# A change to a kernel

A Trainium2 kernel in raw Bass. Each change is traced through the code before it is run; then its result is given, and at the end why.

## The inputs

From the reference program:

~~~python
D_MODEL = 1024
BATCH = 1
SEQ = 256
DEPTH = 1
HEAD_DIM = 64
MIX_WIDTH = D_MODEL
ATT_HEADS = 8
GDN_HEADS = 8
ATT_WIDTH = ATT_HEADS * HEAD_DIM
GDN_WIDTH = GDN_HEADS * HEAD_DIM
MOBA_BLOCK = 256
MOBA_TOPK = 3
MOBA_QCHUNK = 32
GDN_CHUNK = 64
CONV_WIDTH = 4
D_FF = 4 * D_MODEL
REL_BUCKETS = 32
REL_MAX_EXACT = 16
REL_MAX_DIST = 128
EPS = 1e-6
IN_SIZES = [ATT_WIDTH, ATT_WIDTH, ATT_WIDTH, 3 * GDN_WIDTH, GDN_WIDTH, GDN_HEADS, GDN_HEADS]
IN_COLS = sum(IN_SIZES)
CONV_WIDTH_2 = D_MODEL
CONV_K = 3
RET_HEADS = 4
RET_QK_DIM = D_MODEL // RET_HEADS
RET_V_DIM = 2 * RET_QK_DIM
RET_QK = RET_HEADS * RET_QK_DIM
RET_V = RET_HEADS * RET_V_DIM
CHUNK = 128
ROPE_BASE = 10000.0
D_FF_2 = -(-8 * D_MODEL // (3 * 256)) * 256
IN_SIZES_2 = (CONV_WIDTH_2, CONV_WIDTH_2, CONV_WIDTH_2, RET_QK, RET_QK, RET_V, RET_V, D_MODEL, D_MODEL)
N_IN = sum(IN_SIZES_2)
_drawn_inputs = setup_inputs
def setup_inputs(seed=0):
    out = dict(first_inputs(seed))
    for name, value in second_inputs(seed + 1).items():
        if name != "x":
            out[name + "_2"] = value
    return out
def setup_inputs(seed=0):
    import zlib
    import numpy as np
    out = dict(_drawn_inputs(seed))
    spreads = {}
    factors = {'g_ret_2': 6.306, 'g_ffn_2': 3.732}
    for name, (base, spread) in spreads.items():
        noise = np.random.default_rng([zlib.crc32(name.encode()), seed]).standard_normal(out[name].shape)
        drawn = base * np.exp(spread * noise) if base else spread * noise
        out[name] = __import__('jax').numpy.asarray(drawn.astype(out[name].dtype))
    for name, factor in factors.items():
        out[name] = (out[name] * factor).astype(out[name].dtype)
    return out
~~~

## The kernel

This version passes the check below. Parts that the changes do not touch are left out, as marked.

~~~python
import math
from contextlib import ExitStack
import numpy as np
import concourse.bass as bass
from concourse import mybir
F32 = mybir.dt.float32
FR = mybir.dt.float32r
ALU = mybir.AluOpType
ACT = mybir.ActivationFunctionType
AXX = mybir.AxisListType.X
EPS = 1e-6
S = 256
D = 1024
RR = 3
HR = 4
AHEAD = 2
U = 2048
NEG = -1e30
def buckets():
    d = np.arange(256)
# ... lines 21 to 27 stand in the diff
def level_mask(s):
    i = np.arange(128)[:, None]
    j = np.arange(128)[None, :]
    low = (i // (2 * s) == j // (2 * s)) & (i // s % 2 == 1) & (j // s % 2 == 0)
    return (low | (i == j)).astype(np.float32)
def table_gdn():
# ... lines 34 to 36 left out
    parts = [(i <= j).astype(np.float32), -(i < j).astype(np.float32), np.ones((128, 128), np.float32),
# ... lines 38 to 61 left out
def table_dist():
    m = np.arange(128)[:, None, None] + 128 * np.arange(2)[None, :, None]
    n = np.arange(256)[None, None, :]
    a = np.maximum(n - m, 0).astype(np.float32).reshape(128, 512)
# ... lines 66 to 73 stand in the diff
    u += [("A", "w_out", 2 * k) for k in range(4)]
# ... lines 75 to 104 left out
PLAN = plan()
# ... lines 106 to 111 left out
NSM = _at
class Line:
    def __init__(self, sem):
        self.sem, self.at, self.strict = sem, {}, False
    def begin(self, e):
        self.e, self.n, self.met, self.arrivals = e, 0, {}, {}
    def tick(self, *names):
        self.n += 1
        for name in names:
            self.at[name] = self.n
        return 1
    def mark(self, name):
        self.at[name] = self.n
    def wait_ge(self, by, name):
        value = by.at[name] if self.strict else by.at.get(name, 1)
        if value and self.met.get(by, 0) < value:
            self.met[by] = value
            self.e.wait_ge(by.sem, value)
    def wait_dma(self, sem, value=16):
        if self.arrivals.get(sem, 0) < value:
            self.arrivals[sem] = value
            self.e.wait_ge(sem, value)
# ... lines 134 to 138 left out
def bc(a, n):
    return a.unsqueeze(2).broadcast_to([128, a.shape[1], n])
def rep(a, m):
    return a.unsqueeze(1).broadcast_to([128, m, a.shape[1]])
# ... lines 143 to 146 left out
def halves(a):
    return a.rearrange("p (a s) -> p a s", a=2)
# ... lines 149 to 160 left out
def memory(nc, top):
    M = Memory()
    def sb(stack, name, shape, dt=F32):
        return stack.enter_context(nc.sbuf_tensor("t_" + name, shape, dt))
    M.banks = top.enter_context(nc.psum_tensor("banks", [128, 8, 512], F32))
    M.bank = [M.banks[:, i, :] for i in range(8)]
    M.raw = sb(top, "raw", [128, RR, U])
    M.wh = sb(top, "wh", [128, HR, U], FR)
    M.wl = sb(top, "wl", [128, HR, U], FR)
    M.hx = sb(top, "hx", [128, 8, 2, S], FR)
    M.hh, M.hl = M.hx[:, :, 0, :], M.hx[:, :, 1, :]
    M.x = sb(top, "x", [128, 2, D])
    M.xt = sb(top, "xt", [128, 2, D])
    M.ident = sb(top, "ident", [128, 128])
    M.small = sb(top, "small", [128, 256])
    st = M.st = sb(top, "st", [128, 128])
    M.half = sb(top, "half", [128, 128])
    hold = sb(top, "hold", [128, 2048])
    M.wbc = hold[:, 0:1024]
    M.rest = M.wbc.rearrange("p (i n) -> p i n", i=2)
    M.junk, M.junk2 = hold[:, 1024:1536], hold[:, 1536:2048]
    M.ms, M.mp, M.part, M.xpart = st[:, 0:2], st[:, 2:4], st[:, 4:8], st[:, 8:12]
    M.lg, M.sp = st[:, 16:24], st[:, 24:32]
    M.mv, M.rs = st[:, 40:44].rearrange("p (n w) -> p n w", w=2), st[:, 44:46]
    with ExitStack() as p1:
        cin = M.cin = sb(p1, "cin", [128, 12, S + 3])
# ... lines 187 to 189 left out
        M.dU = sb(p1, "dU", [128, 16, 128])
        M.AT = hold[:].rearrange("p (s n) -> p s n", n=128)
        tab = M.tab = sb(p1, "tab", [128, 10, 128])
        gs = M.gs = sb(p1, "gs", [128, 256])
        M.rbc = sb(p1, "rbc", [128, S])[:]
# ... lines 195 to 201 stand in the diff
        M.nearby = M.xt[:].rearrange("p t (s n) -> p (t s) n", n=128)
        M.XT = M.xt[:, 0, :].rearrange("p (s n) -> p s n", n=64)
        fold = tab[:, 7:10, :].rearrange("p a n -> p (a n)")
        M.levels = [fold[:, 64 * l:64 * l + 64] for l in range(len(LEVELS))]
        M.same64, M.eye64 = fold[:, 192:256], fold[:, 256:320]
        M.kT = cout1[:, 0:1024].rearrange("p (j s) -> p j s", j=4)
        M.kq = cout1[:, 1024:3072].rearrange("p (j c w n) -> p j c w n", j=4, c=2, w=2)
        M.kd = tm[:, 0, 0:512]
        M.triu, M.nstrict, M.ones, M.near, M.same, delta, M.cap = (tab[:, i, :] for i in range(7))
        M.delta = delta[:, 0:BASE]
        M.ab = M.dU[:, 0:2, :].rearrange("p a n -> p (a n)")
# ... lines 213 to 218 stand in the diff
        M.pr = M.ng8[:, 256:384].rearrange("p (s i) -> p s i", i=BASE)
        M.co = M.sq[:, 1024:2048]
        M.Ug = [heads(kb[:, g, :]) for g in range(2)]
        M.zt = cout1[:, 0:1024].rearrange("p (c n) -> p c n", c=2)
        M.vn, M.S1 = tm[:, 1, 0:512], tm[:, 1, 512:768]
        M.o_all = M.sq[:, 0:1024].rearrange("p (c n) -> p c n", c=2)
        M.qs, M.r1 = M.sq[:, 1024:1536], M.sq[:, 1536:2048]
        M.osq = kb[:].rearrange("p c n -> p (c n)")
        with ExitStack() as pa:
# ... lines 228 to 230 left out
            M.P = sb(pa, "P", [128, 2, 384])
            M.PT = sb(pa, "PT", [128, 2, 384])
            M.T = sb(pa, "T", [128, 2, 384])
            M.oh, M.ng = M.PT[0:32, 0, :], M.PT[0:8, 1, :]
# ... lines 235 to 240 stand in the diff
        M.tail = sb(p2, "tail", [128, 2, 512])
        M.rl = sb(p2, "rl", [128, 2, 512])
        M.sqb = sb(p2, "sqb", [128, 2, 512])
        M.mh = sb(p2, "mh", [128, 6, S], FR)
        M.ml = sb(p2, "ml", [128, 6, S], FR)
    with ExitStack() as p3:
        M.ya = sb(p3, "ya", [128, 2, D])
        M.Dm = sb(p3, "Dm", [128, 4, 512])
        M.vv = sb(p3, "vv", [128, 2, 512])
# ... lines 250 to 257 left out
            M.rope = sb(pc, "rope", [128, 2, S])
            M.ra = sb(pc, "ra", [128, 2, 2, 512])
            M.dist = M.ra[:, 0, :, :]
        M.gt = sb(p3, "gt", [128, 4, S])
        M.rt = sb(p3, "rt", [128, 2, 512])
        M.ry = sb(p3, "ry", [128, 4, S])
        M.rh = sb(p3, "rh", [128, 4, S], FR)
        M.rlo = sb(p3, "rlo", [128, 4, S], FR)
        M.sg = sb(p3, "sg", [128, 2, 2, 512])
        M.gh = sb(p3, "gh", [128, 8, S], FR)
        M.gl_ = sb(p3, "gl_", [128, 8, S], FR)
        M.bn = sb(p3, "bn", [128, 2, 8])
    with ExitStack() as p4:
        M.gl = sb(p4, "gl", [128, 2, 512])
        M.gsum = sb(p4, "gsum", [128, 2, 512])
        M.usum = sb(p4, "usum", [128, 2, 512])
        M.gtail = sb(p4, "gtail", [128, 2, 512])
        M.utail = sb(p4, "utail", [128, 2, 512])
        M.fh = sb(p4, "fh", [128, 4, S], FR)
        M.fl = sb(p4, "fl", [128, 4, S], FR)
    return M
def build(nc, A, out):
    with ExitStack() as top:
        M = memory(nc, top)
        PE, AC, DV, PO = (Line(top.enter_context(nc.semaphore(n + "_done"))) for n in ("pe", "act", "dve", "pool"))
# ... lines 283 to 290 stand in the diff
        bank, st, gs, tab, ident = M.bank, M.st, M.gs, M.tab, M.ident
        acc = [[0, 1], [2, 3]]
        TAPS = [("tap", a, 3) for a in range(8)]
        def par(name):
            a, w = SM[name]
            return M.small[:, a:a + w]
        def tensor(e):
            q = PE
            q.begin(e)
            free, turn, unit = [None] * 8, [0], [0]
            def take(tile, b=None):
                if b is None:
                    b = 4 + turn[0] % 4
                    turn[0] += 1
                at[tile] = b
                return b
            def opened(b):
                if free[b]:
                    q.wait_ge(*free[b])
            def drain(b, by, name):
                free[b] = (by, name)
            def next_unit():
                i = unit[0]
                unit[0] += 1
                return i
            def all_of(by, name):
                return lambda k: q.wait_ge(by, name)
# ... lines 318 to 354 stand in the diff
                    turn[0] += turn[0] % 2
                b, i = take(tile, pair), next_unit()
                if pair is None:
                    take((tile, 1))
                assert PLAN[i][0] == "B" and b % 2 == 0, (i, PLAN[i], tile)
                h = i % HR
                q.wait_ge(DV, ("lo", i))
# ... lines 362 to 375 left out
                        m.then_inc(q.sem, q.tick(tile, ("unit", i)))
# ... lines 377 to 403 left out
                                m.then_inc(q.sem, q.tick((name, t), *[("unit", i)] * t))
# ... lines 405 to 428 left out
                        m.then_inc(q.sem, q.tick((name, t, c), *[("unit", i0 + 1)] * (t * c)))
                    elif kk == 1 and n == 2 and c == 1:
                        m.then_inc(q.sem, q.tick(*[("unit", i0)] * t))
# ... lines 432 to 439 left out
            def constants(n):
                q.wait_ge(PO, "half")
                for i in range(n):
                    e.matmul(bank[3][:, 0:128], M.half[:], M.half[:], start=True, stop=True)
            def between(g, drains):
# ... lines 445 to 447 left out
                for t in range(2):
# ... lines 449 to 456 left out
                        drain(b, DV, ("xl", g, t, tiles_of(p)[1]))
                    bo = take(("first", g, t))
                    opened(bo)
                    for k in range(8):
                        q.wait_ge(DV, ("lo", i0 + k // 4))
                        for n, (a, w) in enumerate(((0, 0), (0, 1), (1, 0))):
                            q.wait_ge(DV, ("xl", g, t, k))
# ... lines 464 to 466 left out
                            if n == 2 and k == 3:
                                m.then_inc(q.sem, q.tick(*[("unit", i0)] * t))
# ... lines 469 to 487 stand in the diff
                q.wait_dma(LD["onehot"])
                q.wait_dma(LD["rbT"])
# ... lines 490 to 496 stand in the diff
                    q.wait_ge(PO, ("rstd", "in", t))
                    m = e.matmul(bank[b][:, t * 128:t * 128 + 128], M.ms[:, t:t + 1].broadcast_to([128, 128]), ident[:],
                                 start=True, stop=True)
# ... lines 500 to 512 stand in the diff
                    opened(b)
# ... lines 514 to 517 left out
                    drain(b, AC, ("sq" if w < 2 else "tm", w, c))
# ... lines 519 to 528 stand in the diff
                    q.wait_ge(DV, "graw")
# ... lines 530 to 536 stand in the diff
                        for i in range(4):
# ... lines 538 to 540 left out
# ... lines 541 to 547 stand in the diff
                    b = take(("kT", c, w))
                    opened(b)
                    q.wait_ge(DV, name)
                    for a in range(4):
# ... lines 552 to 558 stand in the diff
                for b in bs:
                    opened(b)
# ... lines 561 to 566 left out
                             stop=True).then_inc(q.sem, q.tick(("S", 2 * p + w)))
# ... lines 568 to 589 left out
            for g in range(0, 8, 2):
# ... lines 591 to 595 left out
                for i in range(2):
                    for w, b in enumerate(bs):
# ... lines 598 to 603 left out
                        if i == 1:
# ... lines 605 to 612 stand in the diff
# ... lines 613 to 642 left out
                    m.then_inc(q.sem, q.tick(("U", l, g)))
# ... lines 644 to 897 left out
                    drain(b, DV, ("xl", "ffn", t, tiles_of(p)[1]))
# ... lines 899 to 930 left out
                        m.then_inc(q.sem, q.tick((tile, 0), ("unit", i)))
# ... lines 932 to 947 left out
        def scalar(e):
            q = AC
            q.begin(e)
            done, unit = [0], [0]
            def hi(upto):
                while done[0] < min(upto + 1, len(PLAN)):
# ... lines 954 to 981 stand in the diff
# ... lines 982 to 985 left out
            def norm_half(g, t, c):
                q.wait_ge(DV, ("add", g, t, c))
                square_of(M.x[:, t, cols(c)], M.xpart[:, 2 * t + c:2 * t + c + 1], ("xsq", g, t, c))
            def scale_x(g, t):
                q.wait_ge(PO, ("rstd", g, t))
                e.activation(M.xt[:, t, cols(1)], M.x[:, t, cols(1)], ACT.Copy,
                             scale=M.ms[:, t:t + 1]).then_inc(q.sem, q.tick(("xn", g, t, 1)))
# ... lines 993 to 998 left out
                             scale=w[:, k:k + 1]).then_inc(q.sem, q.tick(("xh", g, t, k)))
            def between(g, w, taken, dst):
# ... lines 1001 to 1018 left out
                for t in range(2):
                    q.wait_ge(PE, ("first", g, t))
                    e.copy(dst[:, t, :], bank[at["first", g, t]][:]).then_inc(q.sem, q.tick(taken(t)))
                    if t == 0:
                        hi(unit[0] + 3)
# ... lines 1024 to 1052 stand in the diff
                o = M.cout[:, 2 * u:2 * u + 2, :]
                e.activation(o, o, ACT.Silu).then_inc(q.sem, q.tick(("silu", u)))
            def token_major(w):
                for c in range(2):
                    b = at["tm", w, c]
                    q.wait_ge(PE, ("tm", w, c))
                    e.copy(M.tm[:, c, w * 512:w * 512 + 512], bank[b][:]).then_inc(q.sem, q.tick(("tm", w, c)))
# ... lines 1060 to 1065 left out
            for u in range(6):
# ... lines 1067 to 1079 left out
                if u in BY_VECTOR:
                    by = DV
                else:
                    by = PO
                    q.wait_ge(PE, ("conv", u))
                    e.copy(M.cin[:, 2 * u:2 * u + 2, 3:], halves(bank[at["conv", u]][:])).then_inc(
                        q.sem, q.tick(("cq", u)))
                if u > 2:
                    if u == 3:
# ... lines 1089 to 1101 stand in the diff
                    e.activation(M.kdx, M.kdx, ACT.Exp).then_inc(q.sem, q.tick("kdx"))
                elif u == 5:
                    silu_of(5)
            def qk(u):
                next_unit()
                q.wait_ge(PE, ("qk", u))
                e.activation((M.qT, M.kTa)[u // 2][:, 2 * (u % 2):2 * (u % 2) + 2, :], halves(bank[at["qk", u]][:]),
                             ACT.Copy, scale=(0.125, 1.0)[u // 2]).then_inc(q.sem, q.tick(("qk", u)))
# ... lines 1110 to 1380 left out
        def vector(e):
            q = DV
            q.begin(e)
            done, unit = [0], [0]
            def lo(upto):
                while done[0] < min(upto + 1, len(PLAN)):
# ... lines 1387 to 1411 stand in the diff
                if op1 is None:
                    return e.tensor_scalar(o, a, s1, None, op0).then_inc(q.sem, q.tick(*names))
                return e.tensor_scalar(o, a, s1, s2, op0, op1).then_inc(q.sem, q.tick(*names))
            def stt(o, a, s, b, op0, op1, *names):
                return e.scalar_tensor_tensor(out=o, in0=a, scalar=s, in1=b, op0=op0,
                                              op1=op1).then_inc(q.sem, q.tick(*names))
# ... lines 1418 to 1449 left out
            def between(g, w, arrived):
# ... lines 1451 to 1462 left out
                trailing_of_x(g, 0, range(5, 8), w)
# ... lines 1464 to 1481 stand in the diff
                    q.wait_ge(q, ("xsq", "in", 0, 0))
                e.scalar_tensor_tensor(out=M.junk2, in0=M.x[:, t, cols(0)], scalar=1.0 / 1024, in1=M.x[:, t, cols(0)],
                                       op0=ALU.mult, op1=ALU.mult, accum_out=M.xpart[:, 2 * t:2 * t + 1]).then_inc(
# ... lines 1485 to 1524 stand in the diff
                    q.wait_ge(AC, "eb1")
                    ts(M.eb1, M.eb1, 1.0, None, ALU.add, None, "eb2")
# ... lines 1527 to 1531 left out
                    q.wait_ge(AC, "ea")
# ... lines 1533 to 1538 stand in the diff
                    e.tensor_reduce(M.rn, heads(M.sq), AXX, ALU.add).then_inc(q.sem, q.tick("rn0"))
# ... lines 1540 to 1560 stand in the diff
# ... lines 1561 to 1565 left out
            q.wait_ge(PO, "rn")
# ... lines 1567 to 1671 left out
            for which, dst in enumerate((M.r1, M.qs)):
# ... lines 1673 to 1676 left out
                if which == 0:
                    q.wait_ge(q, ("onto", 0, 1))
                    q.wait_ge(PO, ("vb", 1))
                    tt(M.r1, M.tm[:, 1, 1024:1536], M.r1, ALU.subtract, "r1")
            next_unit()
            def gated_norm(c):
                o, so = M.o_all[:, c, :], M.so[:, c * 8:c * 8 + 8]
                q.wait_ge(AC, ("osq", c))
                e.tensor_reduce(so, heads(M.osq[:, c * 512:c * 512 + 512]), AXX, ALU.add).then_inc(
                    q.sem, q.tick(("so0", c)))
# ... lines 1687 to 1693 stand in the diff
                tt(heads(o), heads(o), bc(so, 64), ALU.mult, ("on", c))
                q.wait_ge(q, ("on", c))
                q.wait_ge(PO, ("zw", 1))
# ... lines 1697 to 1707 left out
# ... lines 1708 to 1714 stand in the diff
# ... lines 1715 to 1961 left out
        def gpsimd(e):
            q = PO
            q.begin(e)
            def tt(o, a, b, op, *names):
                return e.tensor_tensor(o, a, b, op).then_inc(q.sem, q.tick(*names))
# ... lines 1967 to 1972 left out
            def load_T(h):
                skew, dst = A["skew"], M.Ts[h % 4]
                q.wait_dma(LD["skew"])
                if h >= 4:
                    q.wait_ge(DV, ("P", h - 4))
                e.dma_start(dst[:, 128:384], bass.AP(skew.tensor, h * 128 * 384 + 127,
                                                     [[383, 128], [1, 256]])).then_inc(LD[f"T{h}"], 16)
                e.dma_start(dst[:, 0:128], bass.AP(skew.tensor, h * 128 * 384 + 255,
                                                   [[383, 128], [1, 128]])).then_inc(LD[f"T{h}"], 16)
            e.memset(M.half[:], -0.5).then_inc(q.sem, q.tick("half"))
            e.memset(M.cin[:, :, 0:3], 0.0).then_inc(q.sem, q.tick("pad"))
# ... lines 1984 to 2004 stand in the diff
                tt(o, o, rep(M.rbc, 2), ALU.mult, ("qs", u))
# ... lines 2006 to 2074 left out
        def sync(e):
# ... lines 2076 to 2078 left out
            def weights(i):
# ... lines 2080 to 2110 stand in the diff
                    q.wait_ge(by, ("out", t))
# ... lines 2112 to 2123 left out
def kernel(**inputs):
# ... lines 2125 to 2127 left out
    W = np.empty((len(PLAN), 128, U), np.float32)
    for i, u in enumerate(PLAN):
# ... lines 2130 to 2138 stand in the diff
            W[i] = w[128 * u[2]:128 * u[2] + 256, :].reshape(2, 128, 1024).transpose(1, 0, 2).reshape(128, U)
    small = np.empty((128, NSM), np.float32)
# ... lines 2141 to 2146 left out
    put("conv2", g["w_conv_2"][0].reshape(3, 8, 128).transpose(2, 1, 0).reshape(128, 24))
    for name, key in (("A_log", "A_log"), ("dt_bias", "dt_bias"), ("dec_f", "dec_f_2"), ("dec_b", "dec_b_2"),
# ... lines 2149 to 2158 stand in the diff
        "post_mlp": np.ascontiguousarray(g["post_mlp_norm"][0]),
        "g_final": np.ascontiguousarray(g["g_final_2"]),
    }
    nc = bacc.Bacc("TRN2", target_bir_lowering=False, num_devices=1)
    A = {n: nc.dram_tensor("in_" + n, a.shape, F32, kind="ExternalInput").ap() for n, a in arrays.items()}
# ... lines 2164 to 2169 left out
~~~

## The check

Each version is built for the chip and then run in the instruction-level simulator with its race detector on. The run must end, and the outputs must be finite and agree with the reference within bounds. A version can fail by a data race, a semaphore race, a deadlock, NaN or inf, wrong values, a read of memory that it has not written, or a refusal by the build. The simulator fills memory that was never written with NaN and refuses most reads of bytes that still belong to an earlier tile.

## Change 1, to the kernel above

~~~diff
--- before.py
+++ after.py
@@ -21,7 +21,7 @@
     large = 16 + (np.log(np.maximum(d, 1).astype(np.float32) / np.float32(16))
                   / np.float32(math.log(128 / 16)) * np.float32(16)).astype(np.int32)
     return np.where(d < 16, d, np.minimum(large, 31))
-SPLIT = 4
+PIECES = {0: 4, 1: 4, 2: 2, 3: 2}
 BY_VECTOR = (0, 5)
 BASE = 8
 LEVELS = (8, 16, 32)
@@ -66,8 +66,7 @@
     b = np.maximum(m - n, 0).astype(np.float32).reshape(128, 512)
     return np.ascontiguousarray(np.concatenate([a, b], 1))
 def plan():
-    u = [("Z", "w_in", 3472)]
-    u += [("B", "w_in", 1536 + 256 * i) for i in range(6)]
+    u = [("B", "w_in", 1536 + 256 * i) for i in range(6)]
     u += [("C", "w_in", 3072, k) for k in (0, 4)]
     u += [("B", "w_in", 256 * i) for i in range(4)]
     u += [("C", "w_in", 1024, k) for k in (0, 4)]
@@ -195,7 +194,7 @@
         cin1 = cin[:].rearrange("p a b -> p (a b)")
         cout1 = cout[:].rearrange("p a s -> p (a s)")
         M.ng8 = kb[:, 0, 0:384]
-        M.xT = cout1[:, 0:8 + 8 * S]
+        M.xT = cout1[:, 0:8 * S]
         M.X = cin1[:, 0:1024].rearrange("p (s n) -> p s n", s=16)
         M.sq = cin1[:, 0:2048]
         M.zz = cin1[:, 2048:3072].rearrange("p (t n) -> p t n", t=2)
@@ -213,6 +212,7 @@
         M.sa, M.eb = (gs[:, i:i + 16].rearrange("p (c h) -> p c h", c=2) for i in (0, 16))
         M.sa1, M.eb1, M.sn = gs[:, 0:16], gs[:, 16:32], gs[:, 32:48]
         M.ea, M.beta, M.graw, M.gcum = gs[:, 48:56], gs[:, 56:72], gs[:, 72:88], gs[:, 88:104]
+        M.fold = gs[:, 208:224]
         M.eg, M.kdx, M.rn, M.so = gs[:, 104:120], gs[:, 120:136], gs[:, 136:168], gs[:, 176:192]
         M.ab_ = M.ng8[:, 0:128].rearrange("p (s i) -> p s i", i=BASE)
         M.xc = M.ng8[:, 128:256].rearrange("p (s i) -> p s i", i=BASE)
@@ -235,6 +235,7 @@
             M.rb, M.rrow = M.va[0:32, 0, 0:8], M.va[0:8, 1, 0:384]
             def four(own, other):
                 return [own[:, 0, :], own[:, 1, :], other[:, 0:384], other[:, 384:768]]
+            M.wab = M.P[:, 0, 0:256]
             M.Ps, M.PTs, M.Ts = four(M.P, cin1[:, 1024:1792]), four(M.PT, cout1[:, 0:768]), four(M.T, M.xt[:, 1, :])
     with ExitStack() as p2:
         M.up = sb(p2, "up", [128, 2, 512])
@@ -283,8 +284,8 @@
         raw_in = [top.enter_context(nc.semaphore(f"raw_in{i}")) for i in range(RR)]
         LD = {n: top.enter_context(nc.semaphore("in_" + n)) for n in (
             "x0", "x1", "small", "ident", "tab", "onehot", "neg", "rbT", "scr", "skew", "post_mix", "post_mlp",
-            "dist", "rope", "g_final", "xTa", "xTb", *(f"T{h}" for h in range(8)),
-            *(f"W{i}a" for i in range(SPLIT)))}
+            "dist", "rope", "g_final", "pre", "wab", *(f"T{h}" for h in range(8)), *(f"xT{p}" for p in range(4)),
+            *(f"W{i}_{p}" for i, n in PIECES.items() for p in range(n - 1)))}
         s_out = top.enter_context(nc.semaphore("out_written"))
         at = {}
         H, W = (M.hh, M.hl), (M.wh, M.wl)
@@ -318,37 +319,37 @@
             def transpose(o, i):
                 q.wait_dma(LD["ident"])
                 return e.transpose(o, i, ident[:])
-            def b_unit(tile, arrived, by, name, kind="B", to=None, mid=None, halved=False):
-                b, i = take(tile, to), next_unit()
-                assert PLAN[i][0] == kind, (i, PLAN[i], tile)
+            def b_unit(tile, by, name, mid=None):
+                b, i = take(tile), next_unit()
+                assert PLAN[i][0] == "B", (i, PLAN[i], tile)
                 h = i % HR
-                nt = 1 if kind == "Z" else 2
-                q.wait_ge(*((AC, ("hi", i, 0)) if halved else (DV, ("lo", i))))
+                q.wait_ge(DV, ("lo", i))
                 opened(b)
-                def steps(ks, ns):
-                    return [(c, k, n) for k in ks for c in range(nt) for n in ns]
-                if halved:
-                    order = steps(range(4), (0, 1)) + steps(range(4), (2,)) + steps(range(4, 8), range(3))
-                else:
-                    order = [(c, k, n) for c in range(nt) for k in range(8) for n in range(3)]
+                order = [(c, k, n) for c in range(2) for k in range(8) for n in range(3)]
                 for n_, (c, k, n) in enumerate(order):
-                    if halved and n_ == 8 * nt:
-                        q.wait_ge(DV, ("lo", i, 0))
-                    elif halved and n_ == 12 * nt:
-                        q.wait_ge(DV, ("lo", i))
-                    arrived(k)
                     w, a = ((0, 0), (0, 1), (1, 0))[n]
-                    if halved:
-                        first, last = n_ == 0, n_ == len(order) - 1
-                    else:
-                        first, last = k == 0 and n == 0, k == 7 and n == 2
-                    m = e.matmul(bank[b][:, c * S:c * S + S],
-                                 W[w][:, h, k * 128 * nt + c * 128:k * 128 * nt + c * 128 + 128],
-                                 H[a][:, k, :], start=first, stop=last, skip_group_check=halved)
-                    if n_ == len(order) - 1:
-                        m.then_inc(q.sem, q.tick(tile, ("unit", i)))
+                    m = e.matmul(bank[b][:, c * S:c * S + S], W[w][:, h, k * 256 + c * 128:k * 256 + c * 128 + 128],
+                                 H[a][:, k, :], start=k == 0 and n == 0, stop=k == 7 and n == 2)
                     if mid and n_ == 23:
                         mid()
+                m.then_inc(q.sem, q.tick(tile, ("unit", i)))
+                drain(b, by, name)
+            def pieced_unit(tile, by, name, mid=None):
+                b, i = take(tile), next_unit()
+                assert PLAN[i][0] == "B" and i in PIECES, (i, PLAN[i], tile)
+                h, per = i % HR, 8 // PIECES[i]
+                opened(b)
+                order = [(p, n, k, c) for p in range(PIECES[i]) for n in range(3)
+                         for k in range(p * per, p * per + per) for c in range(2)]
+                for n_, (p, n, k, c) in enumerate(order):
+                    q.wait_ge(*((DV, ("lo", i, p)) if n == 2 else (AC, ("hi", i, p))))
+                    q.wait_ge(*((DV, ("xl", "in", k)) if n == 1 else (AC, ("xh", "in", k))))
+                    w, a = ((0, 0), (0, 1), (1, 0))[n]
+                    m = e.matmul(bank[b][:, c * S:c * S + S], W[w][:, h, k * 256 + c * 128:k * 256 + c * 128 + 128],
+                                 H[a][:, k, :], start=n_ == 0, stop=n_ == len(order) - 1, skip_group_check=True)
+                    if mid and n_ == 23:
+                        mid()
+                m.then_inc(q.sem, q.tick(tile, ("unit", i)))
                 drain(b, by, name)
             def wide_unit(tile, arrived, by, name, mid=None, pair=None):
                 if pair is None:
@@ -469,19 +470,19 @@
                             elif n == 2 and k == 7:
                                 m.then_inc(q.sem, q.tick(("first", g, t), *[("unit", i0 + 1)] * t))
                     drain(bo, *drains[t])
-            constants(9)
             x_in = lambda k: q.wait_ge(DV, ("xl", "in", k))
-            b, i = take("ab", 1), next_unit()
-            opened(b)
-            steps = [(k, n) for n in range(3) for k in range(4)] + [(k, n) for n in (0, 2, 1) for k in range(4, 8)]
-            for k, n in steps:
-                q.wait_ge(*((DV, ("lo", i, k // 4)) if n == 2 else (AC, ("hi", i, k // 4))))
-                q.wait_ge(*((DV, ("xl", "in", k)) if n == 1 else (AC, ("xh", "in", k))))
-                w, a = ((0, 0), (0, 1), (1, 0))[n]
-                m = e.matmul(bank[b][:, 0:S], W[w][:, i % HR, k * 128:k * 128 + 128], H[a][:, k, :],
-                             start=(k, n) == steps[0], stop=(k, n) == steps[-1])
-            m.then_inc(q.sem, q.tick("ab", ("unit", i)))
-            drain(b, AC, "ab")
+            def gates_unit():
+                b = take("ab", 1)
+                opened(b)
+                q.wait_ge(PO, "wab")
+                for kk in range(2):
+                    for g in range(4):
+                        k = 2 * g + kk
+                        q.wait_dma(LD[f"xT{k // 2}"])
+                        m = e.matmul(bank[b][32 * g:32 * g + 32, 0:S], M.wab[:, k * 32:k * 32 + 32],
+                                     M.xT[:, k * S:k * S + S], start=kk == 0, stop=kk == 1, skip_group_check=True)
+                m.then_inc(q.sem, q.tick("ab"))
+                drain(b, AC, "ab")
             def bias_row():
                 b = take("bias", 0)
                 opened(b)
@@ -490,7 +491,7 @@
                 e.matmul(bank[b][0:8, 0:384], M.rb, M.oh, start=True, stop=True).then_inc(q.sem, q.tick("bias"))
                 drain(b, DV, "row")
             def roots():
-                b = take("roots")
+                b = take("roots", 3)
                 opened(b)
                 q.wait_dma(LD["ident"])
                 for t in range(2):
@@ -500,13 +501,15 @@
                 m.then_inc(q.sem, q.tick("roots"))
                 drain(b, AC, "rbc")
             def gates():
-                b = take("gates")
+                b = take("gates", 2)
                 opened(b)
                 q.wait_ge(AC, "ab")
-                transpose(bank[b][:, 0:128], M.ab[:, 0:128])
-                transpose(bank[b][:, 128:256], M.ab[:, 128:256]).then_inc(q.sem, q.tick("gates"))
+                q.wait_ge(DV, "fold")
+                for c in range(2):
+                    m = e.matmul(bank[b][:, c * 16:c * 16 + 16], M.ab[:, c * 128:c * 128 + 128], M.fold, start=True,
+                                 stop=True)
+                m.then_inc(q.sem, q.tick("gates"))
                 drain(b, DV, "eb")
-                bias_row()
             def token_major(w):
                 for c in range(2):
                     b = take(("tm", w, c), 2 * w + c if w < 2 else None)
@@ -519,10 +522,17 @@
             def queries_and_keys():
                 token_major(0)
                 token_major(1)
+            constants(8)
             for u in range(6):
-                b_unit(("conv", u), x_in, *((DV, ("cin", u)) if u in BY_VECTOR else (AC, ("cq", u))), halved=u < 3,
-                       mid=gates if u == 0 else roots if u == 1 else queries_and_keys if u == 5 else None)
-                if u == 2:
+                at_unit = pieced_unit if u < 4 else b_unit
+                at_unit(("conv", u), *((DV, ("cin", u, 1)) if u in BY_VECTOR else (AC, ("cq", u))),
+                        mid=bias_row if u == 2 else queries_and_keys if u == 5 else None)
+                if u == 0:
+                    gates_unit()
+                elif u == 1:
+                    gates()
+                    roots()
+                elif u == 3:
                     b = take("sums")
                     opened(b)
                     q.wait_dma(LD["tab"])
@@ -530,7 +540,6 @@
                     e.matmul(bank[b][:, 0:16], M.triu, M.graw, start=True, stop=True)
                     e.matmul(bank[b][:, 16:32], M.ones, M.graw, start=True, stop=True).then_inc(q.sem, q.tick("sums"))
                     drain(b, DV, "kdx0")
-                elif u == 3:
                     for g in range(4):
                         b = take(("decay", g), g)
                         opened(b)
@@ -541,7 +550,7 @@
                         m.then_inc(q.sem, q.tick(("decay", g)))
                         drain(b, DV, ("dU", g))
             c_block("z", x_in, [(AC, ("zz", t)) for t in range(2)], lambda: token_major(2))
-            b_unit(("qk", 0), x_in, AC, ("qk", 0))
+            b_unit(("qk", 0), AC, ("qk", 0))
             for c in range(2):
                 for w, (src, name) in enumerate(((M.tm[:, c, 512:1024], ("nk", c)), (M.kb[:, c, :], ("kb", c)),
                                                  (M.tm[:, c, 0:512], ("nq", c)))):
@@ -552,7 +561,7 @@
                         m = transpose(bank[b][:, a * 128:a * 128 + 128], src[:, a * 128:a * 128 + 128])
                     m.then_inc(q.sem, q.tick(("kT", c, w)))
                     drain(b, AC, ("kT", c, w))
-            b_unit(("qk", 1), x_in, AC, ("qk", 1))
+            b_unit(("qk", 1), AC, ("qk", 1))
             def att_scores(p):
                 bs = [take(("S", 2 * p + w)) for w in range(2)]
                 q.wait_ge(PO, ("qs", 2 + p // 2))
@@ -605,8 +614,8 @@
                             m.then_inc(q.sem, q.tick(("KQ", g + w)))
                 for w, b in enumerate(bs):
                     drain(b, DV, ("dq", g + w))
-            b_unit(("qk", 2), x_in, AC, ("qk", 2))
-            b_unit(("qk", 3), x_in, AC, ("qk", 3))
+            b_unit(("qk", 2), AC, ("qk", 2))
+            b_unit(("qk", 3), AC, ("qk", 3))
             q.wait_ge(DV, "spread")
             for i in range(2):
                 opened(i)
@@ -954,28 +963,27 @@
                     i = done[0]
                     done[0] += 1
                     r, h = i % RR, i % HR
-                    n = 1024 if PLAN[i][0] == "Z" else U
                     q.wait_dma(raw_in[r], 16 * (i // RR + 1))
                     if i >= HR:
                         q.wait_ge(PE, ("unit", i - HR))
-                    e.copy(M.wh[:, h, 0:n], M.raw[:, r, 0:n]).then_inc(q.sem, q.tick(("hi", i)))
+                    e.copy(M.wh[:, h, :], M.raw[:, r, :]).then_inc(q.sem, q.tick(("hi", i)))
             def next_unit():
                 hi(unit[0] + AHEAD)
                 unit[0] += 1
-            def hi_half(p, n=U):
-                i, n = done[0], n // 2
-                done[0] += p
-                if i < SPLIT and p == 0:
-                    q.wait_dma(LD[f"W{i}a"])
+            def hi_piece(p, parts):
+                i, n = done[0], U // parts
+                done[0] += p == parts - 1
+                if p < PIECES.get(i, 1) - 1:
+                    q.wait_dma(LD[f"W{i}_{p}"])
                 else:
                     q.wait_dma(raw_in[i % RR], 16 * (i // RR + 1))
                 if i >= HR:
                     q.wait_ge(PE, ("unit", i - HR))
-                e.copy(M.wh[:, i % HR, p * n:p * n + n],
-                       M.raw[:, i % RR, p * n:p * n + n]).then_inc(q.sem, q.tick(("hi", i, p), *[("hi", i)] * p))
+                e.copy(M.wh[:, i % HR, p * n:p * n + n], M.raw[:, i % RR, p * n:p * n + n]).then_inc(
+                    q.sem, q.tick(("hi", i, p), *[("hi", i)] * (p == parts - 1)))
             def hi_halves():
-                hi_half(0)
-                hi_half(1)
+                hi_piece(0, 2)
+                hi_piece(1, 2)
             def square_of(a, o, name):
                 q.wait_ge(q, "junk")
                 e.activation(M.junk, a, ACT.Square, scale=1.0 / 32, accum_out=o).then_inc(q.sem, q.tick(name, "junk"))
@@ -1024,29 +1032,25 @@
                         unit[0] += 2
             def leading_of_tokens(*ks):
                 for k in ks:
-                    q.wait_dma(LD["xTa"])
-                    if k >= 4:
-                        q.wait_dma(LD["xTb"])
-                    e.activation(M.hh[:, k, :], M.xT[:, 8 + k * S:8 + k * S + S], ACT.Copy,
-                                 scale=M.xT[:, k:k + 1]).then_inc(q.sem, q.tick(("xh", "in", k)))
-            leading_of_tokens(0, 1)
-            hi_half(0, 1024)
-            leading_of_tokens(2, 3, 4, 5)
-            hi_half(1, 1024)
-            leading_of_tokens(6, 7)
-            hi_halves()
+                    q.wait_dma(LD["pre"])
+                    q.wait_dma(LD[f"xT{k // 2}"])
+                    e.activation(M.hh[:, k, :], M.xT[:, k * S:k * S + S], ACT.Copy,
+                                 scale=par("pre_mix")[:, k:k + 1]).then_inc(q.sem, q.tick(("xh", "in", k)))
+            e.dma_start(M.small[:, 0:8], A["small"][:, 0:8]).then_inc(LD["pre"], 16)
+            for p in range(4):
+                leading_of_tokens(2 * p, 2 * p + 1)
+                hi_piece(p, 4)
+            for p in range(4):
+                hi_piece(p, 4)
             q.wait_ge(PE, "ab")
             e.copy(M.ab, bank[at["ab"]][:, 0:S]).then_inc(q.sem, q.tick("ab"))
-            hi_half(0)
             for t in range(2):
                 q.wait_dma(LD[f"x{t}"])
                 square_of(M.x[:, t, cols(1)], M.xpart[:, 2 * t + 1:2 * t + 2], ("xsq", "in", t, 1))
-            hi_half(1)
-            hi_half(0)
+            hi_halves()
             q.wait_ge(PE, "roots")
             e.copy(M.rbc, bank[at["roots"]][:, 0:S]).then_inc(q.sem, q.tick("rbc"))
-            hi_half(1)
-            unit[0] += 1
+            hi_halves()
             cw = par("conv1").rearrange("p (a k) -> p a k", k=4)
             def silu_of(u):
                 q.wait_ge(DV, ("tap", 2 * u + 1, 3))
@@ -1089,13 +1093,13 @@
                         silu_of(0)
                         silu_of(1)
                     silu_of(u - 1)
-                q.wait_ge(by, ("cin", u))
                 q.wait_ge(PO, "pad")
                 for i in range(2):
                     a = 2 * u + i
+                    q.wait_ge(by, ("cin", u, i))
                     e.activation(M.cout[:, a, :], M.cin[:, a, 0:S], ACT.Copy,
                                  scale=cw[:, a, 0:1]).then_inc(q.sem, q.tick(("tap", a, 0)))
-                if u == 2:
+                if u == 3:
                     q.wait_ge(DV, "gc")
                     e.activation(M.eg, M.gcum, ACT.Exp).then_inc(q.sem, q.tick("eg"))
                     q.wait_ge(DV, "kdx0")
@@ -1387,25 +1391,24 @@
                     i = done[0]
                     done[0] += 1
                     r, h = i % RR, i % HR
-                    n = 1024 if PLAN[i][0] == "Z" else U
                     q.wait_dma(raw_in[r], 16 * (i // RR + 1))
                     q.wait_ge(AC, ("hi", i))
-                    e.tensor_tensor(M.wl[:, h, 0:n], M.raw[:, r, 0:n], M.wh[:, h, 0:n].bitcast(F32),
+                    e.tensor_tensor(M.wl[:, h, :], M.raw[:, r, :], M.wh[:, h, :].bitcast(F32),
                                     ALU.subtract).then_inc(q.sem, q.tick(("lo", i)))
             def next_unit():
                 lo(unit[0] + AHEAD)
                 unit[0] += 1
-            def lo_half(p, n=U):
-                i, n = done[0], n // 2
-                done[0] += p
-                if i < SPLIT and p == 0:
-                    q.wait_dma(LD[f"W{i}a"])
+            def lo_piece(p, parts):
+                i, n = done[0], U // parts
+                done[0] += p == parts - 1
+                if p < PIECES.get(i, 1) - 1:
+                    q.wait_dma(LD[f"W{i}_{p}"])
                 else:
                     q.wait_dma(raw_in[i % RR], 16 * (i // RR + 1))
                 q.wait_ge(AC, ("hi", i, p))
                 a = slice(p * n, p * n + n)
                 e.tensor_tensor(M.wl[:, i % HR, a], M.raw[:, i % RR, a], M.wh[:, i % HR, a].bitcast(F32),
-                                ALU.subtract).then_inc(q.sem, q.tick(("lo", i, p), *[("lo", i)] * p))
+                                ALU.subtract).then_inc(q.sem, q.tick(("lo", i, p), *[("lo", i)] * (p == parts - 1)))
             def tt(o, a, b, op, *names):
                 return e.tensor_tensor(o, a, b, op).then_inc(q.sem, q.tick(*names))
             def ts(o, a, s1, s2, op0, op1, *names):
@@ -1464,18 +1467,17 @@
                 norm_x(g, 1)
                 scale_x(g, 1)
                 trailing_of_x(g, 1, range(8), w)
-                lo_half(0)
-                lo_half(1)
+                lo_piece(0, 2)
+                lo_piece(1, 2)
                 lo(unit[0] + 3)
                 unit[0] += 2
             def trailing_of_tokens(*ks):
                 for k in ks:
-                    q.wait_dma(LD["xTa"])
-                    if k >= 4:
-                        q.wait_dma(LD["xTb"])
+                    q.wait_dma(LD["pre"])
+                    q.wait_dma(LD[f"xT{k // 2}"])
                     q.wait_ge(AC, ("xh", "in", k))
-                    stt(M.hl[:, k, :], M.xT[:, 8 + k * S:8 + k * S + S], M.xT[:, k:k + 1], M.hh[:, k, :].bitcast(F32),
-                        ALU.mult, ALU.subtract, ("xl", "in", k))
+                    stt(M.hl[:, k, :], M.xT[:, k * S:k * S + S], par("pre_mix")[:, k:k + 1],
+                        M.hh[:, k, :].bitcast(F32), ALU.mult, ALU.subtract, ("xl", "in", k))
             def squares(t):
                 q.wait_dma(LD[f"x{t}"])
                 if t:
@@ -1485,40 +1487,42 @@
                                            q.sem, q.tick(("xsq", "in", t, 0)))
                 q.wait_ge(q, ("xsq", "in", t, 0))
                 norm_x("in", t)
-            trailing_of_tokens(0, 1)
-            lo_half(0, 1024)
-            trailing_of_tokens(2, 3, 4, 5)
-            lo_half(1, 1024)
-            trailing_of_tokens(6, 7)
-            lo_half(0)
-            lo_half(1)
-            q.wait_ge(PE, "bias")
-            q.wait_dma(LD["neg"])
-            tt(M.rrow, bank[at["bias"]][0:8, 0:384], M.ng, ALU.add, "row")
-            lo_half(0)
+            for p in range(4):
+                trailing_of_tokens(2 * p, 2 * p + 1)
+                lo_piece(p, 4)
+            for p in range(4):
+                lo_piece(p, 4)
             squares(0)
             squares(1)
-            lo_half(1)
-            unit[0] += 1
+            q.wait_dma(LD["ident"])
+            e.tensor_reduce(M.fold, ident[:].rearrange("p (g j) -> p j g", g=4)[:, 16:32, :], AXX, ALU.add).then_inc(
+                q.sem, q.tick("fold"))
+            lo_piece(0, 2)
+            lo_piece(1, 2)
             cw = par("conv1").rearrange("p (a k) -> p a k", k=4)
             rq, rk = (M.rn.rearrange("p (c w h) -> p c w h", c=2, w=2)[:, :, w, :] for w in range(2))
             q.wait_ge(PE, "gates")
             q.wait_dma(LD["small"])
-            pv = halves(bank[at["gates"]][:, 0:256])
+            pv = halves(bank[at["gates"]][:, 0:32])
             for c in range(2):
                 q.wait_ge(PO, ("rstd", "in", c))
-                stt(M.sa[:, c, :], pv[:, c, 112:120], M.ms[:, c:c + 1], par("dt_bias"), ALU.mult, ALU.add, "sa")
+                stt(M.sa[:, c, :], pv[:, c, 0:8], M.ms[:, c:c + 1], par("dt_bias"), ALU.mult, ALU.add, "sa")
             for c in range(2):
-                ts(M.eb[:, c, :], pv[:, c, 120:128], M.ms[:, c:c + 1], None, ALU.mult, None, "eb")
+                ts(M.eb[:, c, :], pv[:, c, 8:16], M.ms[:, c:c + 1], None, ALU.mult, None, "eb")
             q.wait_ge(q, "sa")
             stt(M.sn, M.sa1, -1.0, M.sa1, ALU.mult, ALU.min, "sn0")
-            lo_half(0)
             def scaled(u):
                 q.wait_ge(PE, ("conv", u))
                 q.wait_ge(AC, "rbc")
-                tt(M.cin[:, 2 * u:2 * u + 2, 3:], halves(bank[at["conv", u]][:]), rep(M.rbc, 2), ALU.mult, ("cin", u))
+                tt(M.cin[:, 2 * u:2 * u + 2, 3:], halves(bank[at["conv", u]][:]), rep(M.rbc, 2), ALU.mult,
+                   ("cin", u, 0), ("cin", u, 1))
             scaled(0)
-            lo_half(1)
+            lo_piece(0, 2)
+            lo_piece(1, 2)
+            q.wait_ge(PE, "bias")
+            q.wait_dma(LD["onehot"])
+            q.wait_dma(LD["neg"])
+            tt(M.rrow, bank[at["bias"]][0:8, 0:384], M.ng, ALU.add, "row")
             for u in range(6):
                 next_unit()
                 if u == 0:
@@ -1533,6 +1537,7 @@
                     stt(M.graw.rearrange("p (c h) -> p c h", c=2), M.sn.rearrange("p (c h) -> p c h", c=2), -1.0,
                         rep(M.ea, 2), ALU.mult, ALU.mult, "graw")
                 elif u == 5:
+                    scaled(5)
                     for c in range(2):
                         for w in range(2):
                             q.wait_ge(AC, ("sq", w, c))
@@ -1540,21 +1545,18 @@
                     q.wait_ge(q, "rn0")
                     ts(rq, rq, EPS, 64.0, ALU.add, ALU.mult, "rn1")
                     ts(rk, rk, EPS, None, ALU.add, None, "rn1")
-                if u in BY_VECTOR and u:
-                    scaled(u)
                 for k in range(1, 4):
                     for i in range(2):
                         a = 2 * u + i
                         q.wait_ge(AC if k == 1 else q, ("tap", a, k - 1))
                         stt(M.cout[:, a, :], M.cin[:, a, k:k + S], cw[:, a, k:k + 1], M.cout[:, a, :], ALU.mult,
                             ALU.add, ("tap", a, k))
-                if u == 2:
+                if u == 3:
                     q.wait_ge(PE, "sums")
                     b = at["sums"]
                     e.tensor_copy(M.gcum, bank[b][:, 0:16]).then_inc(q.sem, q.tick("gc"))
                     q.wait_ge(q, "gc")
                     tt(M.kdx, bank[b][:, 16:32], M.gcum, ALU.subtract, "kdx0")
-                elif u == 3:
                     for g in range(4):
                         b = at["decay", g]
                         q.wait_ge(PE, ("decay", g))
@@ -1687,7 +1689,7 @@
                 q.wait_ge(q, ("so0", c))
                 ts(so, so, EPS, None, ALU.add, None, ("so1", c))
                 if c:
-                    lo_half(0)
+                    lo_piece(0, 2)
                 else:
                     to_second_half(1)
                 q.wait_ge(PO, ("so", c))
@@ -1708,7 +1710,7 @@
             tt(M.o_all[:, 1, :], bank[at["o1"]][:], M.qs, ALU.add, "o1")
             next_unit()
             gated_norm(1)
-            lo_half(1)
+            lo_piece(1, 2)
             next_unit()
             turn_y(1)
             between("mlp", par("pre_mlp"), LD["post_mix"])
@@ -1984,21 +1986,29 @@
             e.dma_start(M.oh, A["onehot"]).then_inc(LD["onehot"], 16)
             e.dma_start(M.ng, A["neg"]).then_inc(LD["neg"], 16)
             e.dma_start(M.rb, A["rbT"]).then_inc(LD["rbT"], 16)
+            q.wait_dma(LD["wab"])
+            q.wait_dma(LD["pre"])
+            o = M.wab.rearrange("p (k j) -> p k j", k=8)
+            tt(o, o, bc(par("pre_mix"), 32), ALU.mult, "wab")
             rstd("in", 0)
             rstd("in", 1)
             e.dma_start(tab[:], A["tab"].rearrange("p (a n) -> p a n", n=128)).then_inc(LD["tab"], 16)
+            def scaled_sums(u):
+                for i in range(2):
+                    o = M.cin[:, 2 * u + i, 3:]
+                    q.wait_ge(AC, ("cq", u))
+                    q.wait_ge(AC, "rbc")
+                    tt(o, o, M.rbc, ALU.mult, ("cin", u, i))
+            scaled_sums(1)
             q.wait_ge(DV, "row")
             e.dma_start(A["scr"], M.rrow).then_inc(LD["scr"], 16)
+            scaled_sums(2)
             q.wait_dma(LD["scr"])
             e.dma_start(A["skew"], bass.AP(A["scr"].tensor, 0, [[384, 8], [0, 128], [1, 384]])).then_inc(LD["skew"], 16)
+            scaled_sums(3)
+            scaled_sums(4)
             load_T(0)
             load_T(1)
-            for u in range(6):
-                if u not in BY_VECTOR:
-                    o = M.cin[:, 2 * u:2 * u + 2, 3:]
-                    q.wait_ge(AC, ("cq", u))
-                    q.wait_ge(AC, "rbc")
-                    tt(o, o, rep(M.rbc, 2), ALU.mult, ("cin", u))
             def scaled(u):
                 o = (M.qT, M.kTa)[u // 2][:, 2 * (u % 2):2 * (u % 2) + 2, :]
                 q.wait_ge(AC, ("qk", u))
@@ -2080,31 +2090,28 @@
                 r = i % RR
                 if i >= RR:
                     q.wait_ge(DV, ("lo", i - RR))
-                n = 1024 if PLAN[i][0] == "Z" else U
-                e.dma_start(M.raw[:, r, 0:n], A["W"][i, :, 0:n]).then_inc(raw_in[r], 16)
-            def half_of(i, p):
-                n = (1024 if PLAN[i][0] == "Z" else U) // 2
-                r = i % RR
+                e.dma_start(M.raw[:, r, :], A["W"][i]).then_inc(raw_in[r], 16)
+            def piece(i, p):
+                r, n = i % RR, U // PIECES[i]
                 if i >= RR:
                     q.wait_ge(DV, ("lo", i - RR))
                 e.dma_start(M.raw[:, r, p * n:p * n + n], A["W"][i, :, p * n:p * n + n]).then_inc(
-                    raw_in[r] if p else LD[f"W{i}a"], 16)
-            a = 8 + 4 * S
-            e.dma_start(M.xT[:, 0:a], A["xT"][:, 0:a]).then_inc(LD["xTa"], 16)
-            half_of(0, 0)
-            e.dma_start(M.xT[:, a:a + 4 * S], A["xT"][:, a:a + 4 * S]).then_inc(LD["xTb"], 16)
-            half_of(0, 1)
-            half_of(1, 0)
-            half_of(1, 1)
-            e.dma_start(ident[:], A["ident"]).then_inc(LD["ident"], 16)
-            e.dma_start(M.small[:, 0:NSM], A["small"]).then_inc(LD["small"], 16)
-            half_of(2, 0)
+                    raw_in[r] if p == PIECES[i] - 1 else LD[f"W{i}_{p}"], 16)
+            for p in range(4):
+                a = slice(p * 2 * S, p * 2 * S + 2 * S)
+                e.dma_start(M.xT[:, a], A["xT"][:, a]).then_inc(LD[f"xT{p}"], 16)
+                piece(0, p)
+            e.dma_start(M.wab, A["wab"]).then_inc(LD["wab"], 16)
+            for p in range(4):
+                piece(1, p)
             for t in range(2):
                 e.dma_start(M.x[:, t, :], A["x"][t * 128:t * 128 + 128, :]).then_inc(LD[f"x{t}"], 16)
-            half_of(2, 1)
-            half_of(3, 0)
-            half_of(3, 1)
-            for i in range(SPLIT, len(PLAN)):
+            e.dma_start(ident[:], A["ident"]).then_inc(LD["ident"], 16)
+            e.dma_start(M.small[:, 8:NSM], A["small"][:, 8:NSM]).then_inc(LD["small"], 16)
+            for i in (2, 3):
+                piece(i, 0)
+                piece(i, 1)
+            for i in range(4, len(PLAN)):
                 weights(i)
             for t in range(2):
                 for by, a in ((AC, slice(0, 384)), (DV, slice(384, 1024))):
@@ -2130,9 +2137,6 @@
         w = g[u[1]][0]
         if u[0] == "B":
             W[i] = w[:, u[2]:u[2] + 256].reshape(8, 128, 256).transpose(1, 0, 2).reshape(128, U)
-        elif u[0] == "Z":
-            W[i, :, 0:1024] = w[:, u[2]:u[2] + 128].reshape(8, 128, 128).transpose(1, 0, 2).reshape(128, 1024)
-            W[i, :, 1024:] = 0
         elif u[0] == "C":
             W[i] = w[128 * u[3]:128 * u[3] + 512, u[2]:u[2] + 512].reshape(4, 128, 512).transpose(1, 0, 2).reshape(128, U)
         else:
@@ -2149,10 +2153,10 @@
                       ("gdn_w", "gdn_norm_w")):
         put(name, np.broadcast_to(g[key][0], (128, SM[name][1])))
     xT = g["x"][0].T.reshape(8, 128, S).transpose(1, 0, 2).reshape(128, 8 * S)
-    xT = np.concatenate([g["pre_mix_norm"][0].reshape(8, 128).T, xT], 1)
     onehot, neg = table_onehot()
     arrays = {
-        "W": W, "x": np.ascontiguousarray(g["x"][0]), "xT": np.ascontiguousarray(xT), "small": small, "ident": np.eye(128, dtype=np.float32),
+        "W": W, "wab": np.ascontiguousarray(g["w_in"][0][:, 3568:3600].reshape(8, 128, 32).transpose(1, 0, 2).reshape(128, 256)),
+        "x": np.ascontiguousarray(g["x"][0]), "xT": np.ascontiguousarray(xT), "small": small, "ident": np.eye(128, dtype=np.float32),
         "tab": table_gdn(), "onehot": onehot, "neg": neg, "rbT": np.ascontiguousarray(g["rel_bias"].T),
         "dist": table_dist(), "rope": table_rope(),
         "post_mix": np.ascontiguousarray(g["post_mix_norm"][0]),
~~~

### Trace

1. Hunks in order.
- `SPLIT` becomes `PIECES`; the "Z" unit leaves `plan()`, so each unit index drops by one.
- `M.xT` loses its 8 leading columns; new views `M.fold = gs[:, 208:224]` and `M.wab = M.P[:, 0, 0:256]`; new semaphores `pre`, `wab`, `xT0..3`, `W{i}_{p}`.
- PE: `b_unit` is simplified; `pieced_unit` and `gates_unit` are new; `roots` is pinned to bank 3, `gates` to bank 2; `sums` moves after unit 3, `bias_row` into unit 2.
- AC and DV: halves become pieces, and the preambles are reordered.
- PO: scales `wab`, and scales conv units 1 to 4 in two parts.
- SP: finer DMAs, a `wab` load, and `small` from column 8.
- Host: `wab` array, plain `xT`, no "Z".

2. Unit numbering. After the AC pieces `done[0]` is 4 and `unit[0]` is 0. At u=0 `hi(2)` does nothing, at u=1 `hi(3)` does nothing, at u=2 `hi(4)` converts unit 4. Before, conv u was unit u+1 and was converted up to u+3; now it is unit u, up to u+2. The lead is the same, so later `hi_halves` and `lo_piece(0, 2)` calls meet the same relative unit. For a later unit `PIECES.get(i, 1) - 1` is 0, so both halves wait `raw_in`.

3. Raw slots. Unit 0 has four 512-column pieces: pieces 0 to 2 raise `W0_0..2`, and piece 3 raises `raw_in[0]` to 16. Unit 3 goes to slot 0 after `q.wait_ge(DV, ("lo", i - RR))`; piece 0 raises `W3_0`, piece 1 brings `raw_in[0]` to 32. The wait is `16 * (i // RR + 1)` = 32 for i=3. Each piece has its own completion wait, so no in-flight pieces share a count.

4. `pieced_unit`. Unit 0 has `per` = 2: piece p holds k = 2p, 2p+1, columns 512p to 512p+511, matching `k * 256`. Units 2 and 3 have `per` = 4 and 1024 columns. For n=0 the waits are `hi` and `xh`; n=1, `hi` and `xl`; n=2, `lo` and `xh`. Each operand is covered. Could one `start` for both column halves spoil the sum? It clears the bits of the whole bank; c=1's first write finds clear bits and overwrites, later ones add, as the Trainium skill's PSUM page says. `b_unit` drops its `arrived` call, but PE has already waited on all eight `xl` and `xh` in unit 0.

5. `gates_unit`. Does it read written bytes? `wab` comes by SP's DMA; PO waits `wab` and `pre`, multiplies in place, and ticks "wab"; PE waits that tick and `xT{k // 2}`. Shapes: stationary [128,32], moving [128,256], output partitions 32g..32g+31, all F32. The output starts 0, 32, 64, 96 are legal column tiles per the Trainium skill's TensorE page. `start` at kk=0 clears one quadrant only, so the four open groups in bank 1 do not clear each other. Different column tiles may use one bank; row tiles are not split here. For g=0 the sum is k=0,1, for g=3 k=6,7: all eight are present.

6. Value of the gates. Host columns 3568..3599 are 32 wide; the old "Z" block started at 3472 and used 112..127, that is 3584..3599, which is now j=16..31. `fold[p, j]` sums `ident[p, 32g + 16 + j]` over g, so it is 1 where p mod 32 = 16+j. The product with `M.ab` sums the four groups into columns 0..15 per token. DV reads 0:8 and 8:16 in each half of 0:32. The pre-norm weight enters through `wab`, and `M.ms` is applied afterwards as before. `fold` waits `ident`, and PE waits DV "fold". The second `start` in bank 2 comes after the first product is complete and loses nothing.

7. Overlaps. `M.xT` is `cout` 0..7, overwritten by the AC tap 0. AC has by then waited PE "ab", and DV `("cin", 0, 0)`, which follows DV's reads of `xT`. `M.ab` lies in `dU`; DV writes `dU` only after PE "gates". `M.wab` lies in P, whose printed users are the attention heads, long after "ab". `gs` 208:224 meets none of the printed views, the last of which ends at 192.

8. `small`. AC loads columns 0:8 under `pre`, SP loads 8:NSM. The lines giving `SM` its offsets and filling `pre_mix` are left out, so that `pre_mix` occupies 0:8 cannot be seen. AC reads `conv1` after DV's `cin` tick, and DV waited `small` before that, so this is ordered.

9. Banks. conv 0..3 take 4,5,6,7; `sums` takes 4 after DV `("cin", 0, 1)`; conv 4 takes 5 after AC `cq` 1; conv 5 takes 6. Bias 0 drains on "row", ab 1 on "ab", gates 2 on "eb", roots 3 on "rbc", before decay opens 0..3. `constants` writes bank 3 from the same engine. The turn is 7 after conv 5, and `wide_unit` rounds an odd turn up, so the evenness assertion holds.

10. Deadlock in the preamble. AC waits "ab": PE needs unit 0 and PO "wab", and PO waits only loads there. PE `gates` needs DV "fold", after `squares`, which need AC's squares, issued after "ab" without waiting on PE again. `roots` needs PO `rstd`, which follows DV. AC "rbc" follows, then `hi` of unit 3. DV passes "gates", `scaled(0)` and unit 3's `lo`, then waits "bias", issued in the middle of unit 2, whose `lo` pieces are already done. No cycle.

11. The loop. PO does `scaled_sums(1)`, needing AC at u=1; AC passes u=0 on DV's `scaled(0)`. Then PO waits "row", which DV gives before its own loop. At u=3 AC issues tap 0 and waits "gc"; DV's taps need that tap 0, then PE "sums" after conv 3, so this resolves. The lines inside the decay block are partly left out. At u=5 DV's `scaled(5)` comes first and waits for conv 5; its mid work needs silu 0..3, given by u=4. That closes too.

12. `("cin", u, i)`. Both DV and PO tick both parts; AC waits each part before reading channel a. DV's later taps read PO's bytes after AC's tap, which waited PO. The printed PE drains name `("cin", u, 1)`. Unprinted users of the old names cannot be seen.

13. Weighing. No fault was met in the printed lines. The riskiest new access is PE's read of `M.wab` in borrowed P space, closed by `q.wait_ge(PO, "wab")`; next is the 0:8 range of `small`, which depends on unseen offsets. The forecast is a pass.

Verdict before the run: it passes the check (chance of passing: 82 in 100).

### Result

The version passed the check.

## Why change 1 passed

A near version deadlocked:

~~~text
DeadlockException: Deadlock detected!
simulate(): machine quiescent with 52 timeline(s) still parked — deadlock:
  core 0 I-109: parked on SemWait { wait: SyncWait { sync_type: semaphore, id: 102, ant_name: Some("dve_done"), wait_mode: sem_ge_imm, wait_value: Some(228), wait_reg: None }, receive_overhead_ns: 0 }
  core 0 I-2051: parked on SemWait { wait: SyncWait { sync_type: semaphore, id: 100, ant_name: Some("pe_done"), wait_mode: sem_ge_imm, wait_value: Some(93), wait_reg: None }, receive_overhead_ns: 7 }
[cut]
~~~

From that version to this one:

~~~diff
--- before.py
+++ after.py
@@ -1052,5 +1052,4 @@
             e.copy(M.rbc, bank[at["roots"]][:, 0:S]).then_inc(q.sem, q.tick("rbc"))
             hi_halves()
-            unit[0] += 1
             cw = par("conv1").rearrange("p (a k) -> p a k", k=4)
             def silu_of(u):
@@ -1501,5 +1500,4 @@
             lo_piece(0, 2)
             lo_piece(1, 2)
-            unit[0] += 1
             cw = par("conv1").rearrange("p (a k) -> p a k", k=4)
             rq, rk = (M.rn.rearrange("p (c w h) -> p c w h", c=2, w=2)[:, :, w, :] for w in range(2))
~~~

It most easily breaks at the read-ahead count. Dropping the "Z" unit makes conv u unit u instead of u+1, while the AC and DV preambles still convert four units, 0 to 3. This version also drops `unit[0] += 1` on both engines, so `hi(unit[0] + AHEAD)` and `lo(unit[0] + AHEAD)` at conv u still reach two units past the current one: `hi(4)` first converts at u=2. Slot reuse is held by `q.wait_ge(PE, ("unit", i - HR))`. Two units ahead, AC waits for PE unit j-2 while unit j is being served.

The near version kept both increments. AC then converts unit j+3 and waits for unit j-1, and DV's `lo` follows AC's `hi`. If PE cannot finish that unit until AC or DV does work issued later in its own stream, nothing moves. The message shows waits on `pe_done` (93) and `dve_done` (228), which fits, and the two versions differ only in those lines. It names the semaphores waited on, but neither the waiting engines nor the unit, so where the loop closes is only likely: beyond the convs, in code largely left out. The rule comes from the code.

On a chip. No chip run of this version is shown, and a pass in the simulator leaves that open.

The trace in hindsight. The forecast was right. Step 2 decided it: unit numbers fall by one and "The lead is the same", recounted as u+2 in the new numbering against u+3 for unit u+1 in the old. Step 2 took AC's `next_unit` calls in the conv loop from left-out lines. Step 8's offset of `pre_mix`, step 9's use of `wide_unit` after conv 5, step 10's need for AC's squares inside `norm_x` and step 11's decay block rested on left-out lines too. The pass shows that `pre_mix` is read correctly and that no unprinted user of the old `cin` names breaks the run. Step 13 ranked `M.wab` riskiest; the near version's failure lay in the counter.

To carry over. When a unit is removed from a plan that several engines walk with their own counters, recompute each counter's starting value against the units already converted, and check which PE unit the ring's reuse wait then names.
